# A change to a kernel

A Trainium2 kernel in raw Bass. Each change is traced through the code before it is run; then its result is given, and at the end why.

## The inputs

From the reference program:

~~~python
D_MODEL = 1024
BATCH = 1
SEQ = 1024
DEPTH = 2
CHUNK = 128
A_HEADS = 4
A_HEAD_DIM = 128
D_A = A_HEADS * A_HEAD_DIM
B_GROUPS = 4
D_B = 512
B_CONV = 3
D_IN_HYB = 2 * D_A + 3 * D_B
D_CAT = D_A + D_B
D_C = D_MODEL
C_CONV = 31
N_EXPERTS = 16
N_GROUPS = 4
EXPERTS_PER_GROUP = N_EXPERTS // N_GROUPS
TOP_K = 2
D_EXPERT = 256
N_EVEN = (DEPTH + 1) // 2
N_ODD = DEPTH // 2
N_MOD = 6
EPS = 1e-6
kernel_name = 'hybrid_sgu_shortconv_conformer_grouped_moe_adaln'
_drawn_inputs = setup_inputs
def setup_inputs(seed: int = 0) -> dict:
    key = jax.random.key(seed)
    ks = jax.random.split(key, 32)
    f32 = jnp.float32
    def nrm(k, shape, scale):
        return jax.random.normal(k, shape, f32) * scale
    d = D_MODEL
    return {
        'x': nrm(ks[0], (BATCH, SEQ, d), 1.0),
        'c': nrm(ks[1], (BATCH, d), 1.0),
        'ada_w': nrm(ks[2], (DEPTH, d, N_MOD * d), 0.5 * d ** -0.5),
        'ada_b': nrm(ks[3], (DEPTH, N_MOD * d), 0.02),
        'norm_mix_g': 1.0 + nrm(ks[4], (DEPTH, d), 0.02),
        'norm_ffn_g': 1.0 + nrm(ks[5], (DEPTH, d), 0.02),
        'hyb_w_in': nrm(ks[6], (N_EVEN, d, D_IN_HYB), d ** -0.5),
        'sgu_ln_g': 1.0 + nrm(ks[7], (N_EVEN, D_A), 0.02),
        'sgu_ln_b': nrm(ks[8], (N_EVEN, D_A), 0.02),
        'sgu_w': nrm(ks[9], (N_EVEN, A_HEADS, CHUNK, CHUNK), CHUNK ** -0.5),
        'sgu_b': 1.0 + nrm(ks[10], (N_EVEN, A_HEADS, CHUNK), 0.02),
        'sconv_w': nrm(ks[11], (N_EVEN, B_CONV, D_B), B_CONV ** -0.5),
        'hyb_w_out': nrm(ks[12], (N_EVEN, D_CAT, d), D_CAT ** -0.5),
        'conf_w1': nrm(ks[13], (N_ODD, d, 2 * D_C), d ** -0.5),
        'conf_b1': nrm(ks[14], (N_ODD, 2 * D_C), 0.02),
        'conf_dw_w': nrm(ks[15], (N_ODD, C_CONV, D_C), C_CONV ** -0.5),
        'conf_dw_b': nrm(ks[16], (N_ODD, D_C), 0.02),
        'conf_ln_g': 1.0 + nrm(ks[17], (N_ODD, D_C), 0.02),
        'conf_ln_b': nrm(ks[18], (N_ODD, D_C), 0.02),
        'conf_w2': nrm(ks[19], (N_ODD, D_C, d), D_C ** -0.5),
        'conf_b2': nrm(ks[20], (N_ODD, d), 0.02),
        'router_w': nrm(ks[21], (d, N_EXPERTS), d ** -0.5),
        'router_bias': nrm(ks[22], (N_EXPERTS,), 0.01),
        'moe_w_gate': nrm(ks[23], (DEPTH, N_EXPERTS, d, D_EXPERT), d ** -0.5),
        'moe_w_up': nrm(ks[24], (DEPTH, N_EXPERTS, d, D_EXPERT), d ** -0.5),
        'moe_w_down': nrm(ks[25], (DEPTH, N_EXPERTS, D_EXPERT, d), D_EXPERT ** -0.5),
        'final_norm_g': 1.0 + nrm(ks[26], (d,), 0.02),
    }
def setup_inputs(seed=0):
    import zlib
    import numpy as np
    out = dict(_drawn_inputs(seed))
    spreads = {}
    factors = {'sgu_ln_g': 47.125,
     'sgu_ln_b': 42.377,
     'sgu_b': 24.185,
     'conf_b1': 7.77,
     'conf_dw_b': 3.899,
     'conf_ln_g': 48.745,
     'conf_ln_b': 46.202,
     'conf_b2': 33.6,
     'final_norm_g': 21.245,
     'norm_ffn_g': 3.395}
    for name, (base, spread) in spreads.items():
        noise = np.random.default_rng([zlib.crc32(name.encode()), seed]).standard_normal(out[name].shape)
        drawn = base * np.exp(spread * noise) if base else spread * noise
        out[name] = jnp.asarray(drawn.astype(out[name].dtype))
    for name, factor in factors.items():
        out[name] = (out[name] * factor).astype(out[name].dtype)
    return out
~~~

## The kernel

This version passes the check below. Parts that the changes do not touch are left out, as marked.

~~~python
from contextlib import ExitStack
import numpy as np
import concourse.bass as bass
from concourse import mybir
F32 = mybir.dt.float32
I32 = mybir.dt.int32
U32 = mybir.dt.uint32
BF16 = mybir.dt.bfloat16
ALU = mybir.AluOpType
ACT = mybir.ActivationFunctionType
AX = mybir.AxisListType
P = 128
D = 1024
T = 1024
KC = D // P
NB = T // P
NL = 2
HT = 512
NH = 2
DA = 512
HEADS = 4
NE = 16
NG = 4
# ... lines 24 to 26 left out
CTAPS = 31
# ... lines 28 to 30 left out
MAXT = MOST + 1
EPS = 1e-6
BIG = 1e30
COL_ADAB, COL_NMIX, COL_NFFN = 0, 96, 112
COL_SC, COL_B1, COL_DWB, COL_LNG, COL_LNB, COL_C = 128, 140, 156, 164, 172, 180
COL_DW = 188
NTAB_B = 52
NDW = CTAPS * KC
NPT = COL_DW + NDW
QW = 256
# ... lines 41 to 54 left out
VORDER = [(_j, 2 * _h + _n) for _h in range(2) for _j in range(2) for _n in range(2)]
NSLOT = 8
SLOT = KC * QW
EXP = KC * 2 * FE + 2 * D
# ... lines 59 to 82 stand in the diff
    return a[n * len(a) // 4:(n + 1) * len(a) // 4]
def beside_out(p, j):
# ... lines 85 to 91 left out
def emptied(g):
    return CONSUMER[:g + 1].count(CONSUMER[g])
def trunk(nc, i, out):
    with ExitStack() as ctx:
        def sb(name, shape, dt=F32):
            return ctx.enter_context(nc.sbuf_tensor(name, shape, dt))
        def sem(name):
            return ctx.enter_context(nc.semaphore(name))
        WX = sb("WX", [P, (NEB - 1) * EXP + NB * D])
        W = WX[:, 0:(NEB - 1) * EXP]
        X = WX[:, (NEB - 1) * EXP:].rearrange("p (b d) -> p b d", b=NB)
        HTR = sb("HTR", [P, KC, T])
        R = sb("R", [P, 4, NB * DA])
        PT = sb("PT", [P, NPT])
        MC = sb("MC", [P, NL, 4, KC])
        IDENT = sb("IDENT", [P, P])
        ONES = sb("ONES", [P, P])
# ... lines 109 to 114 left out
        STACK = sb("STACK", [P, CG])
# ... lines 116 to 119 left out
        EPSC = sb("EPSC", [P, 1])
        SS = sb("SS", [P, NB])
        SD = sb("SD", [P, NB])
        RSTD = sb("RSTD", [P, NB])
# ... lines 124 to 135 left out
        def slot(n, of=NSLOT):
            return W[:, (n % of) * SLOT:(n % of + 1) * SLOT].rearrange("p (k n) -> p k n", k=KC)
        slack = NSLOT * SLOT
# ... lines 139 to 141 left out
        SIG = [W[:, slack + (1 + b) * HT:slack + (2 + b) * HT] for b in range(2)]
        at1 = NSLOT1 * SLOT
        SHIFTED = [W[:, at1 + h * SH * SW:at1 + (h + 1) * SH * SW].rearrange("p (g t) -> p g t", g=SH)
                   for h in range(NH)]
        at1 += NH * SH * SW
        TAPW = [W[:, at1 + b * MAXQ * P:at1 + (b + 1) * MAXQ * P].rearrange(
            "p (g q c) -> p g q c", g=SH, q=MAXQ) for b in range(2)]
# ... lines 149 to 154 stand in the diff
        V = r3(0, NB)
        PB = r3(1, 4)
        YC = R[:, 2:4, :].rearrange("p r (c t) -> p (r c) t", t=T)
        TABS = R[:, 1, 0:4 * P].rearrange("p (a b) -> p a b", a=4)
        CROW = R[0:KC, 1, 4 * P:5 * P]
# ... lines 160 to 166 left out
        GU = [R[:, 0, b * HT:(b + 1) * HT] for b in range(2)]
        GB0 = R[:, 1, 2 * HT:4 * HT]
# ... lines 169 to 180 stand in the diff
        SG = R[:, 1, 3 * D:3 * D + FE]
        AG = R[:, 1, 3 * D + FE:3 * D + 2 * FE]
# ... lines 183 to 192 left out
        SM = R[:, 3, 10 * ne:12 * ne]
# ... lines 194 to 205 left out
        RTF = HTR[0:1, 2, 0:2 * MAXT]
        def hv(n):
            return HTR[:, n, :]
        GBF = hv(6)
        FGB = hv(7)
        OUTS = [XN[b // 4][:, b % 4, :] for b in range(NB)]
        bank = [ctx.enter_context(nc.psum_tensor(f"bank{n}", [P, HT], F32)) for n in range(8)]
# ... lines 213 to 218 stand in the diff
        glu_dram = nc.dram_tensor("glu_scratch", (D, PADC + T), F32, kind="Internal").ap()
        xl = [sem(f"x_loaded{n}") for n in range(2)]
# ... lines 221 to 246 left out
        full = sem("main_bank_full")
        free = {"A": sem("main_bank_emptied_by_act"), "D": sem("main_bank_emptied_by_dve")}
# ... lines 249 to 251 left out
        ya_ok = sem("head_a_output_ready")
        gb_in = [sem(f"gate_rows_in{n}") for n in range(4)]
# ... lines 254 to 263 stand in the diff
        xtr2 = sem("x_piece_transposed")
        xev = sem("x_piece_evicted")
# ... lines 266 to 302 left out
        diag_ok = sem("diagonals_ready")
        cv_ps = sem("conv_half_summed")
# ... lines 305 to 318 stand in the diff
        rows = {n: i[n].rearrange("a (r q) -> (a r) q", q=P)
                for n in ("ada_b", "norm_mix_g", "norm_ffn_g", "conf_b1", "conf_dw_b", "conf_ln_g",
# ... lines 321 to 323 left out
        def on_all(v, n):
            return v.rearrange("(a n) -> a n", a=1).broadcast_to([P, n])
# ... lines 326 to 329 left out
        def wait_used(eng, at):
# ... lines 331 to 333 left out
            elif kind == "a":
                eng.wait_ge(ada_used, summed(n))
# ... lines 336 to 342 stand in the diff
        at = 0
        for name, n in (("sconv", 12), ("conf_b1", 16), ("conf_dw_b", 8), ("conf_ln_g", 8),
# ... lines 345 to 349 left out
        def _(sp):
            sp.dma_start(CROW, rows["c"]).then_inc(c_row, 16)
            for at, (kind, n) in enumerate(ITEMS):
                if at >= NSLOT:
                    wait_used(sp, at - NSLOT)
                if kind == "w":
                    src = W0[n]
                else:
                    g = ada_group(n)
                    src = cols(i["ada_w"][g // 24], (g % 24) * QW)
                sp.dma_start(slot(at), src).then_inc(ring[at % NSLOT], 16)
                if at == NSLOT:
                    sp.dma_start(X[:, 4:8, :], x_rows[:, 4:8, :]).then_inc(xl[1], 16)
                    sp.dma_start(RW[:], i["router_w"].rearrange("(k p) e -> p k e", p=P)).then_inc(small_in, 16)
                    sp.dma_start(RB[:], on_all(i["router_bias"], NE)).then_inc(small_in, 16)
            def expert(l, e, b):
# ... lines 366 to 374 left out
                sp.dma_start(wgu[:, :, 0:FE], pick(g)).then_inc(s, 16)
                sp.dma_start(wgu[:, :, FE:2 * FE], pick(u)).then_inc(s, 16)
# ... lines 377 to 382 stand in the diff
                sp.wait_ge(xn_ok, 8 * (2 * l + 2))
                sp.wait_ge(x_out[l], 16 * 4)
                expert(l, NEB - 1, NEB - 1)
                sp.wait_ge(tab_ok, l + 1)
                def after(e3):
                    done = sp.value_load(RT[0:1, bass.ds(e3 + 1, 1)], min_val=1, max_val=MAXT)
                    sp.wait_ge(dn[l], done)
# ... lines 390 to 394 left out
            sp.wait_ge(full, USED0[-1])
            sp.wait_ge(ada_fin, NADA)
            for b in range(NBROW):
                sp.wait_ge(brow_out[b], 16 * 4)
            sp.wait_ge(zeroed, 16 * (NH + 1))
            for l in range(NL):
                sp.wait_ge(y_out[l], 16)
            def reload(l, nt, b):
                if b == 0:
                    sp.wait_ge(y_out[l], nt * 16 + 16)
                sp.dma_start(X[:, b, :], xs_dram[P * b:P * b + P, :]).then_inc(x_back[b], 16)
            nt = experts(0)
            def weights1(n):
# ... lines 408 to 428 stand in the diff
                    for n in range(2):
                        weights1(n)
            dw = PT[:, COL_DW:COL_DW + NDW].rearrange("p (j c) -> p j c", c=KC)
            for g in range(SH):
                for s in range(SH):
                    j = CTAPS - 1 - SH * MAXQ + s
                    sp.dma_start(TAPC[CG * s:CG * s + CG, g, :, :],
# ... lines 436 to 449 stand in the diff
            for b in range(NB):
                sp.wait_ge(out_ok, b + 1)
                sp.dma_start(out_rows[:, b, :], OUTS[b]).then_inc(o_out, 16)
            sp.wait_ge(o_out, 16 * NB)
        @block.gpsimd
        def _(pool):
            pool.memset(IDENT[:], 0.0).then_inc(const, 1)
            pool.memset(ONES[:], 1.0).then_inc(const, 1)
            pool.memset(EPSC[:], EPS).then_inc(const, 1)
# ... lines 459 to 481 left out
            pool.dma_start(SBB.rearrange("p a b -> p (a b)"),
                           on_all(i["sgu_b"][0].rearrange("h t -> (h t)"), HEADS * P)).then_inc(sgu_in, 16)
# ... lines 484 to 487 left out
            for q in range(16):
                if q == 4:
                    for h in range(NH):
                        s = slice(HT * h, HT * h + HT)
                        pool.dma_start(xn_dram[T:T + P, s], ZERO).then_inc(zeroed, 16)
                        pool.dma_start(xs_dram[T:T + P, s], ZERO).then_inc(y_out[h], 16)
                    pool.dma_start(glu_dram.rearrange("(c p) t -> p c t", p=P)[:, :, 0:PADC],
                                   ZERO[:, 0:KC * PADC].rearrange("p (c t) -> p c t", c=KC)).then_inc(zeroed, 16)
                l, s = q // 8, (2, 5)[q // 4 % 2]
                n = 24 * l + 4 * s + q % 4
# ... lines 498 to 503 stand in the diff
                    pool.dma_start(xn_dram[P * b:P * b + P, :], XN[b // 4][:, b % 4, :]).then_inc(xn_out[l], 16)
# ... lines 505 to 542 left out
                pool.wait_ge(xg_in[l], more * 16 + 48)
# ... lines 544 to 557 stand in the diff
            act.wait_ge(c_ps, 1)
            act.activation(CAB[:], X1[:, 0:KC].unsqueeze(2).broadcast_to([P, KC, 32]),
                           ACT.Silu).then_inc(ca_ok, 1)
            steps = [0]
            def link(ins):
                steps[0] += 1
                ins.then_inc(act_ch, 1)
                act.wait_ge(act_ch, steps[0])
            def gate_rows(dst, n):
                for b in range(NBROW):
                    act.wait_ge(brow_out[b], 16 * (n + 1))
                act.dma_start(dst, on_all(g_dram[n], D)).then_inc(gb_in[n], 16)
# ... lines 570 to 578 left out
            def evict_ht(r, l, ffn, h, beside=lambda k: None):
                for k in range(0, KC, 2):
# ... lines 581 to 583 left out
                    act.activation(HTR[:, k, HT * h:HT * h + HT], TB_[0][:], ACT.Identity,
                                   bias=MC[:, l, 2 * ffn + 1, k:k + 1],
                                   scale=MC[:, l, 2 * ffn, k:k + 1]).then_inc(tev_a, 1)
            def take(g):
                act.wait_ge(full, g + 1)
                return M[g % 4]
            def experts(l):
                act.wait_ge(lg, 4 * l + 4)
                gate_rows(GBF, 2 * l + 1)
                if l == NL - 1:
                    act.dma_start(FGB, on_all(i["final_norm_g"], D)).then_inc(small_in, 16)
                def evict_tile(n_tr):
                    act.wait_ge(xtr[l], n_tr)
                    for k in range(4):
                        ins = act.activation(XT[:, k, :], TB_[0][:, k * P:(k + 1) * P], ACT.Identity,
                                             bias=MC[:, l, 3, k:k + 1], scale=MC[:, l, 2, k:k + 1])
# ... lines 600 to 603 left out
                def hidden(t):
                    act.wait_ge(gu[l], t + 1)
                    act.activation(SG, M[0][:, 0:FE], ACT.Silu).then_inc(sg_ok[l], 1)
                    evict_tile(t + 2)
# ... lines 608 to 621 stand in the diff
                    for b in (2 * p, 2 * p + 1):
                        link(act.activation(JUNK, X[:, b, :], ACT.Square, accum_out=SS[:, b:b + 1]))
                    if p % 2:
                        s = slice(2 * p - 2, 2 * p + 2)
                        act.activation(SD[:, s], SS[:, s], ACT.Sqrt, bias=EPSC[:],
                                       scale=1.0 / D).then_inc(rms_sd, 1)
                act.wait_ge(z_in, l + 1)
                act.activation(SCO, TA, ACT.Sigmoid).then_inc(sco_ok, 1)
                act.wait_ge(full, g0 + 16)
                for b in range(4, NB):
                    act.activation(XN[1][:, b % 4, :], X[:, b, :], ACT.Copy,
                                   scale=RSTD[:, b:b + 1]).then_inc(xn_ok, 1)
# ... lines 634 to 653 left out
            for n in range(8):
                act.activation(PB[:, n // 2, HT * (n % 2):HT * (n % 2) + HT],
                               take(GROUPS["cg"] + n)[:], ACT.Copy).then_inc(free["A"], 1)
            act.wait_ge(full, GROUPS["sgu"] + 8)
            act.wait_ge(free["D"], emptied(GROUPS["bg"]))
            gate_rows(GB0, 0)
            for n in range(8):
                if n >= 2:
                    act.wait_ge(ya_ok, n - 1)
                act.activation(GU[n % 2], take(GROUPS["u"] + n)[:], ACT.Gelu).then_inc(free["A"], 1)
            x_pieces(0, GROUPS["wo"])
            experts(0)
            def gate1(n):
                g = GROUPS["w1"] + 2 * n
                ct, h = w1_group(n)
                if n >= 2:
# ... lines 670 to 705 stand in the diff
                link(act.activation(JUNK, X[:, b, :], ACT.Square, accum_out=SS[:, b:b + 1]))
                act.activation(SD[:, b:b + 1], SS[:, b:b + 1], ACT.Sqrt, bias=EPSC[:],
                               scale=1.0 / D).then_inc(fin_sd, 1)
        @block.tensor
        def _(pe):
            pe.wait_ge(const, 7)
            pe.wait_ge(c_row, 16)
            pe.transpose(X1[:, 0:KC], CROW, IDENT[0:KC, 0:KC]).then_inc(c_ps, 1)
# ... lines 714 to 736 left out
            def reduce_ada(n):
# ... lines 738 to 748 left out
                dst = (X0, X1)[n % 2]
# ... lines 750 to 763 left out
            def transposes(r, h, ks=range(KC)):
                for k in ks:
# ... lines 766 to 768 left out
                    if q >= 2:
                        pe.wait_ge((tev_a, tev_d)[q % 2], q // 2)
                    for b in range(4):
                        ins = pe.transpose(TB_[q % 2][:, P * b:P * b + P],
                                           XN[h][:, b, P * k:P * k + P], IDENT[:])
                    ins.then_inc(tr, 1)
            def ht_ready(r, h):
                pe.wait_ge(tev_a, 4 * r + 4 * h + 4)
                pe.wait_ge(tev_d, 4 * r + 4 * h + 4)
            def main(g):
                if g >= 4:
                    pe.wait_ge(free[CONSUMER[g - 4]], emptied(g - 4))
                return M[g % 4]
            def product(g, lhs, rhs, kc=KC):
                dst = main(g)
                for k in range(kc):
                    ins = pe.matmul(dst[:], lhs(k), rhs(k), start=(k == 0), stop=(k == kc - 1))
                return ins.then_inc(full, 1)
# ... lines 787 to 815 left out
            def logits_by_token(l, p):
                pe.wait_ge(lev, 4 * l + p + 1)
                pe.wait_ge(quads_ok, 1)
                for n in range(2):
                    c = NE * (2 * p + n)
# ... lines 821 to 833 stand in the diff
                            router_shift(l)
                        if (p, j) in ((2, 1), (2, 2), (3, 1)):
                            logits(l, {(2, 1): 0, (2, 2): 1, (3, 1): 2}[p, j])
                        if (p, j) in ((2, 3), (3, 0), (3, 3)):
                            logits_by_token(l, {(2, 3): 0, (3, 0): 1, (3, 3): 2}[p, j])
                logits(l, 3, range(6))
                x_piece(l, 3, 3)
                logits(l, 3, (6, 7))
                logits_by_token(l, 3)
            def rows_of(g, src, w, n):
                dst = main(g)
                for b in range(2):
                    t0 = P * (2 * n + b)
# ... lines 847 to 862 left out
            def experts(l, g_last):
# ... lines 864 to 867 left out
                pe.matmul(X1[:, 0:up_to], TRIB[:], MMB.rearrange("p a b -> p (a b)"), start=True, stop=False,
                          skip_group_check=True)
# ... lines 870 to 967 left out
            for n in range(8):
                hd, h = n // 2, n % 2
                dst = main(GROUPS["sgu"] + n)
# ... lines 971 to 980 left out
            pe.wait_ge(free["D"], emptied(GROUPS["bg"] + 7))
# ... lines 982 to 985 left out
            project(GROUPS["wo"], YC, wo_item, 0, lambda p: None, beside_out)
            experts(0, GROUPS["wo"] + 15)
            keep_warm(20)
            transposes(2, 0)
            def item1(n):
# ... lines 991 to 1042 stand in the diff
            steps = [0]
            def link(ins):
                steps[0] += 1
                ins.then_inc(dch, 1)
                dve.wait_ge(dch, steps[0])
            def tt(o, a, b, op):
                return dve.tensor_tensor(o, a, b, op)
# ... lines 1050 to 1073 left out
            def ada_finish(n):
# ... lines 1075 to 1077 left out
                src = (X0, X1)[n % 2]
# ... lines 1079 to 1088 left out
                else:
                    link(tt(o, src[:, 0:2], PT[:, c0:c0 + 2], ALU.add))
                    g0 = (COL_NMIX if s == 1 else COL_NFFN) + 8 * l + 2 * h
                    dve.scalar_tensor_tensor(out=o, in0=o, scalar=1.0, in1=PT[:, g0:g0 + 2],
                                             op0=ALU.add, op1=ALU.mult).then_inc(ada_fin, 1)
            def beside(wn, n, evict=None):
                todo = beside_of(wn, n)
                for a in todo:
                    ada(a)
                if evict is not None:
                    evict()
                for a in todo:
                    ada_finish(a)
            def rms_apply(r, h):
                dve.wait_ge(rms_sd, 2 * r + h + 1)
                s = slice(4 * h, 4 * h + 4)
                link(dve.reciprocal(RSTD[:, s], SD[:, s]))
                for b in range(4 * h, 4 * h + 4):
                    dve.tensor_scalar(XN[h][:, b % 4, :], X[:, b, :], RSTD[:, b:b + 1], None,
                                      ALU.mult).then_inc(xn_ok, 1)
            def evict_ht(r, l, ffn, h, ks=range(1, KC, 2)):
                dve.wait_ge(ada_fin, NADA if r else ks[-1] + 1)
                for k in ks:
                    dve.wait_ge(tr, 8 * r + 8 * h + k + 1)
                    dve.tensor_scalar(HTR[:, k, HT * h:HT * h + HT], TB_[1][:],
                                      MC[:, l, 2 * ffn, k:k + 1], MC[:, l, 2 * ffn + 1, k:k + 1],
                                      ALU.mult, ALU.add).then_inc(tev_d, 1)
            def take(g):
                dve.wait_ge(full, g + 1)
                return M[g % 4]
# ... lines 1119 to 1303 left out
            def router_weights(l):
                dve.wait_ge(small_in, 32)
                dve.wait_ge(ada_fin, NADA)
                sh = [P, KC, NE]
# ... lines 1308 to 1311 left out
                link(tt(both, RW[:], MC[:, l, 3, :].unsqueeze(2).broadcast_to(sh), ALU.mult))
                dve.tensor_reduce(RSH[:], both.rearrange("p k e -> p e k"), AX.X, ALU.add).then_inc(rws_ok, 1)
            def router_shift(l):
                dve.wait_ge(cst_ps, l + 1)
                dve.tensor_copy(CST[:], X0[:, 0:NE]).then_inc(cst_ok, 1)
            def logits_out(l, p):
                dve.wait_ge(lg, 4 * l + p + 1)
# ... lines 1319 to 1327 stand in the diff
                        if beside(p, j) is not None:
                            ada_finish(beside(p, j))
                        if (p, j) == (1, 3):
                            router_weights(l)
                        if (p, j) == (2, 0):
                            router_shift(l)
                        if (p, j) in ((2, 1), (2, 2), (3, 1)):
                            logits_out(l, {(2, 1): 0, (2, 2): 1, (3, 1): 2}[p, j])
                        if (p, j) == (2, 3):
                            rms_apply(r, 0)
                logits_out(l, 3)
                dve.wait_ge(rms_sd, 2 * r + 2)
                link(dve.reciprocal(RSTD[:, 4:NB], SD[:, 4:NB]))
            def add_out(g, p, j, gb, tmp, b2=None):
                c, b, n = QW * j, 2 * p, j
                sh = [P, 2, QW]
# ... lines 1344 to 1346 left out
                bias = None if b2 is None else b2[:, c:c + QW].unsqueeze(1).broadcast_to(sh)
# ... lines 1348 to 1391 left out
            for n in range(8):
# ... lines 1393 to 1401 left out
                def tap(j):
                    return PT[:, COL_SC + 4 * j + c:COL_SC + 4 * j + c + 1]
# ... lines 1404 to 1408 left out
            for n in range(8):
# ... lines 1410 to 1412 left out
                beside(WBG + n // 4, n % 4,
                       lambda: tt(o, o, take(g)[:], ALU.mult).then_inc(free["D"], 1))
            for n in range(8):
                c, h = n // 2, n % 2
                o = YC[:, c, HT * h:HT * h + HT]
                def gate():
                    dve.wait_ge(free["A"], emptied(GROUPS["u"] + n))
                    tt(o, o, GU[n % 2], ALU.mult).then_inc(ya_ok, 1)
                beside(WU + n // 4, n % 4, gate)
            dve.wait_ge(gb_in[0], 16)
            project_in(GROUPS["wo"], 1, 0, GB0, TMPO, beside=beside_out)
            route(0)
            experts(0)
# ... lines 1426 to 1472 stand in the diff
            for b in range(NB):
                last_norm(b)
INPUTS = ["x", "c", "ada_w", "ada_b", "norm_mix_g", "norm_ffn_g", "hyb_w_in", "sgu_ln_g", "sgu_ln_b",
          "sgu_w", "sgu_b", "sconv_w", "hyb_w_out", "conf_w1", "conf_b1", "conf_dw_w", "conf_dw_b",
          "conf_ln_g", "conf_ln_b", "conf_w2", "conf_b2", "router_w", "router_bias", "moe_w_gate",
# ... lines 1478 to 1492 left out
~~~

## The check

Each version is built for the chip and then run in the instruction-level simulator with its race detector on. The run must end, and the outputs must be finite and agree with the reference within bounds. A version can fail by a data race, a semaphore race, a deadlock, NaN or inf, wrong values, a read of memory that it has not written, or a refusal by the build. The simulator fills memory that was never written with NaN and refuses most reads of bytes that still belong to an earlier tile.

## Change 1, to the kernel above

~~~diff
--- before.py
+++ after.py
@@ -59,24 +59,24 @@
 NEB = 4
 ITEM0 = len(ITEMS)
 NSLOT1 = 4
-NW1 = 12
+NW1 = 20
 SH = 4
 CG = P // SH
-QTAPS = [2, 2, 2, 2, 2, 2, 4, 6]
-MAXQ = max(QTAPS)
+MAXQ = 3
+NSTEP = 2 * KC
 PADC = 32
 SW = HT + SH * (MAXQ - 1)
 GROUPS = {}
 CONSUMER = []
 for _name, _who in (("v", "A" * 8), ("cg", "A" * 8), ("sgu", "D" * 8), ("hb", "D" * 8),
                     ("bg", "D" * 8), ("u", "A" * 8), ("wo", "D" * 16), ("w1", "AD" * 16),
-                    ("var", "A" * 2), ("w2", "D" * 16)):
+                    ("w2", "D" * 16)):
     GROUPS[_name] = len(CONSUMER)
     CONSUMER += list(_who)
 USED0 = [GROUPS["v"] + 6, GROUPS["v"] + 8]
 USED0 += [GROUPS[_g] + 4 * (_j + 1) for _g in ("cg", "hb", "bg", "u") for _j in range(2)]
 USED0 += [GROUPS["wo"] + 16] * 4
-USED1 = ([GROUPS["w1"] + 8 * (_j // 2 + 1) for _j in range(8)]
+USED1 = ([GROUPS["w1"] + 4 * (_j // 2 + 1) for _j in range(16)]
          + [GROUPS["w2"] + 16] * 4)
 def beside_of(wn, n):
     a = BESIDE[wn]
@@ -149,6 +149,13 @@
         at1 += 2 * MAXQ * P
         TAPC = W[:, at1:at1 + SH * MAXQ * KC].rearrange("p (g q c) -> p g q c", g=SH, q=MAXQ)
         ZERO = W[:, slack + 3 * HT:slack + 4 * HT]
+        at1 += SH * MAXQ * KC
+        GB1 = W[:, at1:at1 + D]
+        B2B = W[:, at1 + D:at1 + 2 * D]
+        MUB = W[:, at1 + 2 * D:at1 + 2 * D + HT]
+        PART = W[:, at1 + 2 * D + HT:at1 + 2 * D + 2 * HT]
+        TMP1 = [W[:, slack:slack + HT], ZERO]
+        RSB = [TMP1[0], SIG[0]]
         def r3(n, a):
             return R[:, n, :].rearrange("p (a b) -> p a b", a=a)
         XN = [r3(0, 4), r3(2, 4)]
@@ -169,12 +176,6 @@
         TMPO = [R[:, 1, b * HT:(b + 1) * HT] for b in range(2)]
         GT = R[:, 0:2, :].rearrange("p r (c t) -> p (r c) t", t=T)
         CV = YC
-        MUB = [R[:, 0, b * HT:(b + 1) * HT] for b in range(2)]
-        SQ = [R[:, 0, (2 + b) * HT:(3 + b) * HT] for b in range(2)]
-        RSB = [R[:, 0, (4 + b) * HT:(5 + b) * HT] for b in range(2)]
-        GB1 = R[:, 1, 0:D]
-        B2B = R[:, 1, D:2 * D]
-        TMP1 = [R[:, 1, 2 * D + b * HT:2 * D + (b + 1) * HT] for b in range(2)]
         XG = R[:, 1, 0:D]
         XT = R[:, 1, D:2 * D].rearrange("p (k t) -> p k t", k=KC)
         YS = R[:, 1, 2 * D:3 * D]
@@ -213,6 +214,7 @@
         M = bank[0:4]
         TB_ = bank[4:6]
         X0, X1 = bank[6], bank[7]
+        LNP, LNT = (TB_[0], X0), (TB_[1], X1)
         xn_dram = nc.dram_tensor("xn_scratch", (T + P, D), F32, kind="Internal").ap()
         xs_dram = nc.dram_tensor("xsum_scratch", (T + P, D), F32, kind="Internal").ap()
         g_dram = nc.dram_tensor("gate_scratch", (4, D), F32, kind="Internal").ap()
@@ -254,10 +256,15 @@
         dch = sem("dve_step")
         act_ch = sem("act_step")
         conv_ok = sem("conv_ready")
-        cen_ok = sem("centred")
+        ln_ps = sem("ln_quarters_summed")
+        ln_part = sem("ln_quarters_evicted")
+        ln_tot = sem("ln_totals_summed")
+        mub_ok = sem("mean_ready")
+        cen_ok = [sem(f"centred{h}") for h in range(NH)]
         sq1_ok = sem("squares_ready")
-        sq1_used = sem("squares_used")
-        nrm_ok = sem("normalised")
+        dev_ok = sem("deviation_ready")
+        rsb_ok = sem("inverse_deviation_ready")
+        nrm_ok = [sem(f"normalised{h}") for h in range(NH)]
         z_ok = sem("z_ready")
         quads_ok = sem("quadrant_sums_made")
         xpj = sem("x_piece_updated")
@@ -305,14 +312,13 @@
         tapc_in = sem("tap_columns_loaded")
         glu_out = sem("glu_half_stored")
         sh_in = [sem(f"shifted_half_loaded{h}") for h in range(NH)]
-        mu_ps = sem("mean_summed")
         def cols(w, c0):
             return w.rearrange("(k p) n -> p k n", p=P)[:, :, c0:c0 + QW]
         w_in, w_out = i["hyb_w_in"][0], i["hyb_w_out"][0]
         W0 = [cols(w_in, sec * DA + h * QW) for sec in (1, 3, 4, 2, 0) for h in range(2)]
         W0 += [cols(w_out, h * QW) for h in range(4)]
         w1, w2 = i["conf_w1"][0], i["conf_w2"][0]
-        W1 = [cols(w1, part * D + h * QW) for h in range(4) for part in (1, 0)]
+        W1 = [cols(w1, part * D + h * QW) for _ in range(NH) for h in range(4) for part in (1, 0)]
         W1 += [cols(w2, h * QW) for h in range(4)]
         x_rows = i["x"][0].rearrange("(b p) d -> p b d", p=P)
         out_rows = out[0].rearrange("(b p) d -> p b d", p=P)
@@ -336,7 +342,7 @@
             else:
                 eng.wait_ge(full, USED0[n])
         def w1_group(n):
-            return (n % 2, n // 2) if n < 4 else (n // 2, n % 2)
+            return n % KC, n // KC
         block = ctx.enter_context(nc.Block())
         TABLES = [(TABS[0:96, 0, :], rows["ada_b"]), (TABS[96:112, 0, :], rows["norm_mix_g"]),
                   (TABS[112:128, 0, :], rows["norm_ffn_g"])]
@@ -377,6 +383,8 @@
                 sp.dma_start(wd, pick(dw)).then_inc(s, 16)
             def experts(l):
                 for e in range(NEB - 1):
+                    if e == NEB - 2:
+                        sp.wait_ge(xpj, 16 * (l + 1))
                     expert(l, e, e)
                 sp.wait_ge(xg_in[l], 16)
                 sp.wait_ge(xtr2, 16 * (l + 1))
@@ -408,21 +416,21 @@
                 if n >= NSLOT1:
                     sp.wait_ge(full, USED1[n - NSLOT1])
                 sp.dma_start(slot(n, NSLOT1), W1[n]).then_inc(ring[n % NSLOT1], 16)
-            def shifted_half(c, h):
-                n = [n for n in range(16) if w1_group(n) == (c, h)][0]
+            def shifted_half(n):
+                c, h = w1_group(n)
                 sp.wait_ge(free["D"], emptied(GROUPS["w1"] + 2 * n + 1))
                 t0 = PADC + HT * h
                 sp.dma_start(glu_dram[P * c:P * c + P, t0:t0 + HT],
                              GT[:, c, HT * h:HT * h + HT]).then_inc(glu_out, 16)
-                sp.wait_ge(glu_out, 16 * (2 * c + h + 1))
-                if c >= 1:
-                    sp.wait_ge(cv_ps, 2 * (c - 1) + h + 1)
-                back = SH * QTAPS[c]
+                sp.wait_ge(glu_out, 16 * (n + 1))
+                if n >= 2:
+                    sp.wait_ge(cv_ps, n - 1)
+                back = SH * MAXQ
                 for s in range(SH):
                     src = bass.AP(tensor=glu_dram.tensor, offset=P * c * (PADC + T) + t0 - back + s,
                                   ap=[[PADC + T, CG], [CG * (PADC + T), SH], [1, HT + back - SH]])
-                    sp.dma_start(SHIFTED[h][CG * s:CG * s + CG, :, 0:HT + back - SH], src
-                                 ).then_inc(sh_in[h], 16)
+                    sp.dma_start(SHIFTED[n % 2][CG * s:CG * s + CG, :, 0:HT + back - SH], src
+                                 ).then_inc(sh_in[n % 2], 16)
             for b in range(NB):
                 reload(0, nt, b)
                 if b == 3:
@@ -436,14 +444,13 @@
                                  dw[CG * g:CG * g + CG, j:j + SH * (MAXQ - 1) + 1:SH, :]).then_inc(tapc_in, 16)
             for n in range(2, NSLOT1):
                 weights1(n)
-            for c in range(KC):
-                for h in range(NH):
-                    shifted_half(c, h)
-                if c % 2 and NSLOT1 + c < NW1:
-                    weights1(NSLOT1 + c - 1)
-                    weights1(NSLOT1 + c)
+            for n in range(NSTEP):
+                shifted_half(n)
+                if n % 2 and NSLOT1 + n < NW1:
+                    weights1(NSLOT1 + n - 1)
+                    weights1(NSLOT1 + n)
             sp.wait_ge(full, USED1[-1])
-            sp.wait_ge(free["D"], emptied(GROUPS["var"] - 1))
+            sp.wait_ge(free["D"], emptied(GROUPS["w1"] + 31))
             nt = experts(1)
             for b in range(NB):
                 reload(1, nt, b)
@@ -498,6 +505,10 @@
                 pool.wait_ge(ada_fin, n + 1)
                 pool.dma_start(g_dram[q // 4:q // 4 + 1, q % 4 * QW:(q % 4 + 1) * QW], BROW[q % NBROW]
                                ).then_inc(brow_out[q % NBROW], 16)
+            def centre0():
+                pool.wait_ge(mub_ok, 1)
+                for k in range(KC):
+                    pool.tensor_tensor(CV[:, k, 0:HT], CV[:, k, 0:HT], MUB, ALU.subtract).then_inc(cen_ok[0], 1)
             for l in range(NL):
                 for b in range(NB):
                     pool.wait_ge(xn_ok, 8 * (2 * l + 1) + b + 1)
@@ -544,14 +555,18 @@
                 if l == 0:
                     pool.wait_ge(tapc_in, 16 * SH * SH)
                     pool.wait_ge(quads_ok, 1)
-                    for c in range(KC):
-                        if c >= 2:
-                            pool.wait_ge(cv_ps, 2 * (c - 1))
-                        sh = [P, SH, QTAPS[c], CG]
-                        pool.tensor_tensor(TAPW[c % 2][:, :, 0:QTAPS[c], :],
-                                           STACK[:].unsqueeze(1).unsqueeze(1).broadcast_to(sh),
-                                           TAPC[:, :, MAXQ - QTAPS[c]:, c].unsqueeze(3).broadcast_to(sh),
+                    for n in range(NSTEP):
+                        if n == 12:
+                            centre0()
+                        if n >= 2:
+                            pool.wait_ge(cv_ps, n - 1)
+                        sh = [P, SH, MAXQ, CG]
+                        pool.tensor_tensor(TAPW[n % 2], STACK[:].unsqueeze(1).unsqueeze(1).broadcast_to(sh),
+                                           TAPC[:, :, :, n % KC].unsqueeze(3).broadcast_to(sh),
                                            ALU.mult).then_inc(diag_ok, 1)
+                    pool.wait_ge(rsb_ok, 1)
+                    for k in range(KC):
+                        pool.tensor_tensor(CV[:, k, 0:HT], CV[:, k, 0:HT], RSB[0], ALU.mult).then_inc(nrm_ok[0], 1)
         @block.scalar
         def _(act):
             act.dma_start(X[:, 0:4, :], x_rows[:, 0:4, :]).then_inc(xl[0], 16)
@@ -608,14 +623,16 @@
                 hidden(0)
                 with act.Fori(1, nt) as t:
                     hidden(t)
-            def x_pieces(l, g0):
+            def x_pieces(l, g0, beside=lambda p, j: None):
                 for p in range(4):
                     for j in range(4):
+                        beside(p, j)
                         q = 16 * l + 4 * p + j
                         act.wait_ge(xtr2, q + 1)
                         act.activation(HTR[:, 2 * j:2 * j + 2, 2 * P * p:2 * P * (p + 1)],
                                        TB_[q % 2][:].rearrange("p (k t) -> p k t", k=2),
                                        ACT.Copy).then_inc(xev, 1)
+                    beside(p, 4)
                     act.wait_ge(xpj, 16 * l + 4 * p + 4)
                     act.dma_start(xs_dram[2 * P * p:2 * P * (p + 1), :].rearrange("(b q) d -> q b d", q=P),
                                   X[:, 2 * p:2 * p + 2, :]).then_inc(x_out[l], 16)
@@ -670,36 +687,61 @@
                     act.wait_ge(free["D"], emptied(g - 3))
                 act.activation(SIG[n % 2], take(g)[:], ACT.Sigmoid,
                                bias=PT[:, COL_B1 + KC + ct:COL_B1 + KC + ct + 1]).then_inc(free["A"], 1)
+            def squares_of(h):
+                return HTR[:, :, HT * h:HT * h + HT]
+            def quarters_out(h, v):
+                act.wait_ge(ln_ps, 2 * h + v + 1)
+                act.activation(PART, LNP[h][:], ACT.Copy).then_inc(ln_part, 1)
+            def mean_out(h):
+                act.wait_ge(ln_tot, 2 * h + 1)
+                act.activation(MUB, LNT[h][:], ACT.Copy, scale=1.0 / (CG * D)).then_inc(mub_ok, 1)
+            def squares(h):
+                for k in range(KC):
+                    act.wait_ge(cen_ok[h], k + 1)
+                    act.activation(squares_of(h)[:, k, :], CV[:, k, HT * h:HT * h + HT],
+                                   ACT.Square).then_inc(sq1_ok, 1)
+            def deviation(h):
+                act.wait_ge(ln_tot, 2 * h + 2)
+                act.activation(RSB[h], LNT[h][:], ACT.Sqrt, bias=EPSC[:],
+                               scale=1.0 / (CG * D)).then_inc(dev_ok, 1)
+            def swish(h):
+                s = slice(HT * h, HT * h + HT)
+                for k in range(KC):
+                    act.wait_ge(nrm_ok[h], k + 1)
+                    act.activation(CV[:, k, s], CV[:, k, s], ACT.Silu,
+                                   bias=PT[:, COL_LNB + k:COL_LNB + k + 1],
+                                   scale=PT[:, COL_LNG + k:COL_LNG + k + 1]).then_inc(z_ok, 1)
             rms_sums(2, 0)
             evict_ht(2, 1, 0, 0)
             rms_sums(2, 1)
-            for n in range(16):
-                if n == 2:
+            gate_rows(GB1, 2)
+            act.dma_start(B2B, on_all(i["conf_b2"][0], D)).then_inc(gb_in[2], 16)
+            for n in range(NSTEP):
+                if n == 4:
                     evict_ht(2, 1, 0, 1)
                 gate1(n)
-            act.wait_ge(conv_ok, KC)
-            gate_rows(GB1, 2)
-            act.dma_start(B2B, on_all(i["conf_b2"][0], D)).then_inc(gb_in[2], 16)
-            for h in range(NH):
-                s = slice(HT * h, HT * h + HT)
-                for k in range(KC):
-                    act.wait_ge(cen_ok, KC * h + k + 1)
-                    m = KC * h + k - 2
-                    if m >= 0 and m % KC < KC - 1:
-                        act.wait_ge(sq1_used, (KC - 1) * (m // KC) + m % KC + 1)
-                    elif m >= 0:
-                        act.wait_ge(full, GROUPS["var"] + m // KC + 1)
-                    act.activation(SQ[k % 2], CV[:, k, s], ACT.Square).then_inc(sq1_ok, 1)
-                act.activation(RSB[h], take(GROUPS["var"] + h)[:], ACT.Sqrt, bias=EPSC[:],
-                               scale=1.0 / D).then_inc(free["A"], 1)
-            for h in range(NH):
-                s = slice(HT * h, HT * h + HT)
-                for k in range(KC):
-                    act.wait_ge(nrm_ok, KC * h + k + 1)
-                    act.activation(CV[:, k, s], CV[:, k, s], ACT.Silu,
-                                   bias=PT[:, COL_LNB + k:COL_LNB + k + 1],
-                                   scale=PT[:, COL_LNG + k:COL_LNG + k + 1]).then_inc(z_ok, 1)
-            x_pieces(1, GROUPS["w2"])
+                if n == 10:
+                    quarters_out(0, 0)
+                if n == 11:
+                    mean_out(0)
+                if n == 12:
+                    squares(0)
+                if n == 13:
+                    quarters_out(0, 1)
+                if n == 14:
+                    deviation(0)
+            swish(0)
+            def second_half(p, j):
+                if (p, j) == (0, 2):
+                    quarters_out(1, 0)
+                    mean_out(1)
+                    squares(1)
+                if (p, j) == (0, 4):
+                    quarters_out(1, 1)
+                    deviation(1)
+                if (p, j) == (1, 0):
+                    swish(1)
+            x_pieces(1, GROUPS["w2"], second_half)
             experts(1)
             for b in range(NB):
                 act.wait_ge(x_back[b], 32)
@@ -821,13 +863,14 @@
                     ins = pe.matmul(X1[:, c:c + NE], L4[p % 2][:, P * n:P * n + P], QUADS, start=True,
                                     stop=True)
                 ins.then_inc(lt_ps, 1)
-            def project(g0, src, item, l, ready, beside=lambda p, j: None):
+            def project(g0, src, item, l, ready, beside=lambda p, j: None, behind=lambda p, j: None):
                 for p in range(4):
                     ready(p)
                     for j in range(4):
                         rows_of(g0 + 4 * p + j, src, item(j), p)
                         if beside(p, j) is not None:
                             reduce_ada(beside(p, j))
+                        behind(p, j)
                         if p or j:
                             x_piece(l, *divmod(4 * p + j - 1, 4))
                         if (p, j) == (2, 0):
@@ -991,52 +1034,63 @@
                 before = len(range(n % NSLOT1, ITEM0, NSLOT))
                 pe.wait_ge(ring[n % NSLOT1], 16 * (before + n // NSLOT1 + 1))
                 return slot(n, NSLOT1)
-            def conv_taps(c):
-                pe.wait_ge(diag_ok, c + 1)
-                if c >= 1:
-                    pe.wait_ge(conv_ok, c)
-                nq = QTAPS[c]
-                for h in range(NH):
-                    pe.wait_ge(sh_in[h], 16 * SH * (c + 1))
-                    for q in range(nq):
-                        for g in range(SH):
-                            ins = pe.matmul((X0, X1)[h][CG * g:CG * g + CG, :], TAPW[c % 2][:, g, q, :],
-                                            SHIFTED[h][:, g, SH * q:SH * q + HT],
-                                            start=(q == 0), stop=(q == nq - 1))
-                    ins.then_inc(cv_ps, 1)
-            def mean(c):
-                pe.wait_ge(conv_ok, c + 1)
-                if c == 0:
+            def conv_taps(n):
+                pe.wait_ge(diag_ok, n + 1)
+                if n >= 2:
+                    pe.wait_ge(conv_ok, n - 1)
+                pe.wait_ge(sh_in[n % 2], 16 * SH * (n // 2 + 1))
+                for q in range(MAXQ):
+                    for g in range(SH):
+                        ins = pe.matmul((X0, X1)[n % 2][CG * g:CG * g + CG, :], TAPW[n % 2][:, g, q, :],
+                                        SHIFTED[n % 2][:, g, SH * q:SH * q + HT],
+                                        start=(q == 0), stop=(q == MAXQ - 1))
+                ins.then_inc(cv_ps, 1)
+            def quarter_sums(h, of):
+                for k in range(KC):
+                    c = CG * (k % SH)
+                    ins = pe.matmul(LNP[h][c:c + CG, :], ONES[:, 0:CG], of(k), start=(k < SH), stop=(k >= SH))
+                ins.then_inc(ln_ps, 1)
+            def mean_quarters(h):
+                pe.wait_ge(conv_ok, KC * h + KC)
+                if h == 0:
                     pe.wait_ge(tev_a, 8 * 2)
                     pe.wait_ge(tev_d, 8 * 2)
-                for h in range(NH):
-                    ins = pe.matmul(TB_[h][:], ONES[:], CV[:, c, HT * h:HT * h + HT],
-                                    start=(c == 0), stop=(c == KC - 1), skip_group_check=True)
-                return ins
-            for n in range(16):
+                quarter_sums(h, lambda k: CV[:, k, HT * h:HT * h + HT])
+            def square_quarters(h):
+                pe.wait_ge(sq1_ok, KC * h + KC)
+                quarter_sums(h, lambda k: HTR[:, k, HT * h:HT * h + HT])
+            def total(h, v):
+                pe.wait_ge(ln_part, 2 * h + v + 1)
+                pe.matmul(LNT[h][:], ONES[:], PART, start=True, stop=True).then_inc(ln_tot, 1)
+            for n in range(NSTEP):
                 c, h = w1_group(n)
-                if n == 2:
+                if n == 4:
                     transposes(2, 1)
                 ht_ready(2, h)
                 for part in range(2):
-                    w = item1(2 * (c // 2) + part)
+                    w = item1(2 * (4 * h + c // 2) + part)
                     cols_of(GROUPS["w1"] + 2 * n + part, w, 2 * (c % 2) + h)
-                if n >= 3 and n % 2:
-                    m = n // 2 - 1
-                    conv_taps(m)
-                    if m:
-                        mean(m - 1)
-            conv_taps(KC - 1)
-            mean(KC - 2)
-            mean(KC - 1).then_inc(mu_ps, 1)
-            for h in range(NH):
-                dst = main(GROUPS["var"] + h)
-                for k in range(KC):
-                    pe.wait_ge(sq1_ok, KC * h + k + 1)
-                    ins = pe.matmul(dst[:], ONES[:], SQ[k % 2], start=(k == 0), stop=(k == KC - 1))
-                    ins.then_inc(*((sq1_used, 1) if k < KC - 1 else (full, 1)))
-            project(GROUPS["w2"], CV, lambda j: item1(8 + j), 1,
-                    lambda p: pe.wait_ge(z_ok, KC * (p // 2) + KC))
+                if n >= 1:
+                    conv_taps(n - 1)
+                if n == 9:
+                    mean_quarters(0)
+                if n == 10:
+                    total(0, 0)
+                if n == 12:
+                    square_quarters(0)
+                if n == 13:
+                    total(0, 1)
+            def second_half(p, j):
+                if (p, j) == (0, 1):
+                    conv_taps(NSTEP - 1)
+                if (p, j) == (0, 2):
+                    mean_quarters(1)
+                    total(1, 0)
+                if (p, j) == (1, 0):
+                    square_quarters(1)
+                    total(1, 1)
+            project(GROUPS["w2"], CV, lambda j: item1(16 + j), 1,
+                    lambda p: pe.wait_ge(z_ok, KC * (p // 2) + KC), behind=second_half)
             experts(1, GROUPS["w2"] + 15)
         @block.vector
         def _(dve):
@@ -1319,9 +1373,10 @@
                 if p >= 2:
                     dve.wait_ge(lt_ps, 4 * l + p - 1)
                 dve.tensor_copy(L4[p % 2], X0[:, 0:2 * P]).then_inc(lev, 1)
-            def project_in(g0, r, l, gb, tmp, b2=None, beside=lambda p, j: None):
+            def project_in(g0, r, l, gb, tmp, b2=None, beside=lambda p, j: None, before=lambda p, j: None):
                 for p in range(4):
                     for j in range(4):
+                        before(p, j)
                         if beside(p, j) is not None:
                             ada(beside(p, j))
                         add_out(g0 + 4 * p + j, p, j, gb, tmp, b2)
@@ -1426,47 +1481,57 @@
             rms_apply(2, 0)
             evict_ht(2, 1, 0, 0)
             rms_apply(2, 1)
-            for n in range(16):
+            def taps(n):
+                c, h = w1_group(n)
+                o, p = CV[:, c, HT * h:HT * h + HT], GT[:, c, :]
+                def tap(j):
+                    return PT[:, COL_DW + KC * j + c:COL_DW + KC * j + c + 1]
+                link(dve.tensor_scalar(o, p[:, HT * h:HT * h + HT], tap(CTAPS - 1),
+                                       PT[:, COL_DWB + c:COL_DWB + c + 1], ALU.mult, ALU.add))
+                for d in range(SH * MAXQ + 1, CTAPS):
+                    t0 = 0 if h else d
+                    link(dve.scalar_tensor_tensor(out=o[:, t0:HT], in0=p[:, HT * h + t0 - d:HT * h + HT - d],
+                                                  scalar=tap(CTAPS - 1 - d), in1=o[:, t0:HT],
+                                                  op0=ALU.mult, op1=ALU.add))
+            def conv_in(n):
+                c, h = w1_group(n)
+                o = CV[:, c, HT * h:HT * h + HT]
+                dve.wait_ge(cv_ps, n + 1)
+                tt(o, o, (X0, X1)[n % 2][:], ALU.add).then_inc(conv_ok, 1)
+            def inverse_deviation(h):
+                dve.wait_ge(dev_ok, h + 1)
+                dve.reciprocal(RSB[h], RSB[h]).then_inc(rsb_ok, 1)
+            for n in range(NSTEP):
                 c, h = w1_group(n)
                 g = GROUPS["w1"] + 2 * n + 1
-                if n == 2:
+                if n == 4:
                     evict_ht(2, 1, 0, 1)
                 dve.wait_ge(free["A"], emptied(g - 1))
                 dve.scalar_tensor_tensor(out=GT[:, c, HT * h:HT * h + HT], in0=take(g)[:],
                                          scalar=PT[:, COL_B1 + c:COL_B1 + c + 1],
                                          in1=SIG[n % 2], op0=ALU.add, op1=ALU.mult).then_inc(free["D"], 1)
-                if h == 0:
-                    continue
                 dve.wait_ge(free["D"], emptied(g))
-                o, p = CV[:, c, :], GT[:, c, :]
-                def tap(j):
-                    return PT[:, COL_DW + KC * j + c:COL_DW + KC * j + c + 1]
-                link(dve.tensor_scalar(o, p, tap(CTAPS - 1), PT[:, COL_DWB + c:COL_DWB + c + 1],
-                                       ALU.mult, ALU.add))
-                for d in range(SH * QTAPS[c] + 1, CTAPS):
-                    link(dve.scalar_tensor_tensor(out=o[:, d:T], in0=p[:, 0:T - d],
-                                                  scalar=tap(CTAPS - 1 - d), in1=o[:, d:T],
-                                                  op0=ALU.mult, op1=ALU.add))
-                dve.wait_ge(cv_ps, 2 * c + 1)
-                tt(o[:, 0:HT], o[:, 0:HT], X0[:], ALU.add)
-                dve.wait_ge(cv_ps, 2 * c + 2)
-                tt(o[:, HT:T], o[:, HT:T], X1[:], ALU.add).then_inc(conv_ok, 1)
-            dve.wait_ge(conv_ok, KC)
-            dve.wait_ge(mu_ps, 1)
-            for h in range(NH):
-                s = slice(HT * h, HT * h + HT)
-                link(dve.tensor_scalar(MUB[h], TB_[h][:], 1.0 / D, None, ALU.mult))
-                for k in range(KC):
-                    tt(CV[:, k, s], CV[:, k, s], MUB[h], ALU.subtract).then_inc(cen_ok, 1)
-            for h in range(NH):
-                s = slice(HT * h, HT * h + HT)
-                dve.wait_ge(free["A"], emptied(GROUPS["var"] + h))
-                link(dve.reciprocal(RSB[h], RSB[h]))
-                dve.wait_ge(cen_ok, KC * h + KC)
-                for k in range(KC):
-                    tt(CV[:, k, s], CV[:, k, s], RSB[h], ALU.mult).then_inc(nrm_ok, 1)
+                if n == KC:
+                    conv_in(n - 1)
+                if n == 14:
+                    inverse_deviation(0)
+                taps(n)
+                if n >= 1 and n != KC:
+                    conv_in(n - 1)
+            def second_half(p, j):
+                if (p, j) == (0, 2):
+                    conv_in(NSTEP - 1)
+                if (p, j) == (0, 3):
+                    dve.wait_ge(mub_ok, 2)
+                    for k in range(KC):
+                        tt(CV[:, k, HT:T], CV[:, k, HT:T], MUB, ALU.subtract).then_inc(cen_ok[1], 1)
+                if (p, j) == (1, 1):
+                    inverse_deviation(1)
+                    dve.wait_ge(rsb_ok, 2)
+                    for k in range(KC):
+                        tt(CV[:, k, HT:T], CV[:, k, HT:T], RSB[1], ALU.mult).then_inc(nrm_ok[1], 1)
             dve.wait_ge(gb_in[2], 32)
-            project_in(GROUPS["w2"], 3, 1, GB1, TMP1, B2B)
+            project_in(GROUPS["w2"], 3, 1, GB1, TMP1, B2B, before=second_half)
             route(1)
             experts(1)
             dve.wait_ge(small_in, 48)
~~~

### Trace

1. Hunks in order.
 - Constants: `NW1 = 20`, `MAXQ = 3`, `NSTEP = 16`, the "var" groups removed, and `USED1` now 16 + 4 entries.
 - W views: GB1, B2B, MUB, TMP1 and RSB move from R into W, and PART is new there.
 - Banks: `LNP, LNT = (TB_[0], X0), (TB_[1], X1)`.
 - Semaphores: new ln_*, mub_ok, dev_ok and rsb_ok; per-half cen_ok and nrm_ok; sq1_used and mu_ps removed.
 - W1 list and `w1_group`: `return n % KC, n // KC`.
 - SP: a wait on xpj before expert 2; shifted_half per step n.
 - Pool: centre0, TAPW per step, normalising of half 0.
 - Act: x_pieces gets `beside`; LN evictions, squares and swish per half.
 - PE: project gets `behind`; conv_taps per step; quarter sums and totals.
 - DVE: `before`, then taps, conv_in and inverse_deviation per step.

2. Space in W. FE is 256 if W ends where ZERO ends: EXP = 4096 + 2048 = 6144, so W = 18432 elements. slack = 8*2048 = 16384, and ZERO ends at 18432. at1 starts at 8192. SHIFTED takes 2*4*520 = 4160 (to 12352), TAPW 2*384 (to 13120), TAPC 96 (to 13216). GB1 runs to 14240, B2B to 15264, MUB to 15776 and PART to 16288, below 16384. It fits, and none of these overlaps TMP1[0] at 16384.

3. Does an expert load of layer 1 overwrite GB1 or TMP1 while add_out still uses them? Experts 0 and 1 cover 0 to 12288, behind `sp.wait_ge(full, USED1[-1])`. Expert 2 covers 12288 to 18432, behind `sp.wait_ge(xpj, 16 * (l + 1))`, which counts the sixteen pieces. This closes.

4. RSB[0] is TMP1[0]. Pool reads it for the half 0 normalising, and DVE writes TMP1 from w2 group 0 on. Group 0 waits z_ok 8, which waits nrm_ok[0] 8, so the Pool reads come first. RSB[1] is SIG[0], last read by the gate of n=14. deviation(1) needs ln_tot 4, which needs conv_ok 16, which is later. Both close.

5. Order of halves and aliasing of R. `w1_group` now gives n=0..7 as (0..7, 0) and n=8..15 as (0..7, 1). The second half's transposes move to `if n == 4: transposes(2, 1)`. They read `XN[h][:, b, P * k:P * k + P]` with h=1. `XN = [r3(0, 4), r3(2, 4)]`, so XN[1] is R[:, 2, 0:4096], block b at 1024*b. `CV = YC` and YC is R[:, 2:4, :] with t=1024, so CV[:, c] for c=0..3 is R[:, 2, 1024c : 1024c+1024]. Thus CV[:, c, 0:512] is the first 512 columns of XN[1] block c.

6. Who writes CV early? The old code did `if h == 0: continue`, and its first h=1 step was n=2, after transposes(2, 1). The new loop calls `taps(n)` from n=0. taps(0) writes `o`, which is R[:, 2, 0:512]; taps(1) writes 1024:1536, taps(2) 2048:2560 and taps(3) 3072:3584. DVE makes all four writes before its `evict_ht(2, 1, 0, 1)` at n=4.

7. Does anything order taps against the PE reads? At n=3 PE runs conv_taps(2): `if n >= 2: pe.wait_ge(conv_ok, n - 1)` asks conv_ok 1. DVE raises that in conv_in(0), after taps(1). So taps(0) and taps(1) are finished and XN[1] blocks 0 and 1 already hold convolution sums when the transpose reads them: wrong input for tokens 512 up.

8. taps(2) and taps(3). conv_taps(2) also waits sh_in, which follows only the gate of n=2 (free["D"]) through SP, and the gate stands in front of taps(2). Nothing PE waits for before transposes(2, 1) covers taps(2). In the other direction, DVE at n=2 waits only free["A"], full, its own link steps and cv_ps 2, none of which follows the transposes. PE's k=0 transpose of block 2 reads R[:, 2, 2048:2176] while taps(2), eighteen linked operations (one tensor_scalar and d = 13..30) over 512 columns, writes 2048:2560. A read and a write of the same bytes on two engines are left unordered. The Trainium skill's architecture overview states that engines run in parallel and synchronise only through semaphores. The later waits on tev_d inside transposes concern the TB_ banks and come after the k=0 and k=1 reads. This stands as a data race.

9. PSUM of the LN part. mean_quarters(0) writes TB_[0] after `pe.wait_ge(tev_a, 8 * 2)` and tev_d. mean_quarters(1) writes X0 after conv_ok 16, so conv_in(14) has read it; total(1, 0) writes X1 after conv_in(15). PART is rewritten by quarters_out(h, v) only after a later ln_ps, which PE raises behind the preceding total. In quarter_sums each strip has start at k<4 and stop at k>=4. These close.

10. Waits between PE and Act in w2. PE at (0, 2) runs `behind(p, j)`: mean_quarters(1), then total(1, 0), whose wait is ln_part 3. Only afterwards does it issue x_piece(0, 1). Act at (0, 1) waits `xtr2, q + 1` = 18, which is piece (0, 1). Its quarters_out(1, 0), the third ln_part, stands at the top of (0, 2), after that wait. PE waits for Act and Act for PE: a cycle. x_piece's body is left out, but `xtr2, 16 * (l + 1)` after sixteen pieces fits one increment per piece. This is a deadlock, in w2, after all of w1.

11. HTR as squares buffer. squares(0) writes columns 0:512 of HTR once centring has begun, behind cen_ok[0]. centre0 waits mub_ok 1, which follows conv_ok 8, and the w1 groups of half 0 precede mean_quarters(0) on PE. The half 1 products read columns 512 up. No conflict.

12. Weighing. Two faults stand. The unordered access between transposes(2, 1) and taps(2) or taps(3) on R[:, 2] arises at w1 steps 2 to 4, on every schedule without an ordering semaphore. The ln_part and xtr2 cycle is certain too, but is reached only in w2. Wrong values from taps(0) and taps(1) would be seen only in an output, which the cycle prevents. The race is met first, so the forecast is a data race, with the hang next.

Verdict before the run: it fails with a data race (chance of passing: 3 in 100).

### Result

The version failed with a data race.

~~~text
RaceCondition: Single-core race (core 0)
READ(R) without proper synchronization with prior op WRITE(R) which is DVE instruction #911, but this READ is only synchronized with DVE instructions through #891.
Prior Instruction I-6448 : DVE TensorTensor wait:S[conv_half_summed]>=2 out=[dt.float32@R_set+9216:[[16384, 128], [1, 512]]] in=[dt.float32@R_set+9216:[[16384, 128], [1, 512]], dt.float32@bank7_set:[[512, 128], [1, 512]]] op=AluOpType.add  update:S[conv_ready]++1
Current Instruction I-3582 :  PE Matmult out=[dt.float32@bank4_set+128:[[512, 128], [1, 128]]] in=[dt.float32@IDENT_set:[[128, 128], [1, 128]], dt.float32@R_set+9216:[[16384, 128], [1, 128]]] start_tensor_calc=True stop_tensor_calc=True is_transpose=True tile_size=(128, 128) tile_position=(0, 0) 
~~~

## Trying a fix

Steps 6 to 8 found it: offset 9216 is CV[:, 1, 0:512] and XN[1] block 1, written by conv_in(1) (#911) beside the k=0 transpose into bank4+128; cover ends at #891. Transposing must precede taps(0). Step 10's cycle is mended too: pieces before `behind`.

~~~diff
--- before.py
+++ after.py
@@ -718,5 +718,5 @@
             act.dma_start(B2B, on_all(i["conf_b2"][0], D)).then_inc(gb_in[2], 16)
             for n in range(NSTEP):
-                if n == 4:
+                if n == 0:
                     evict_ht(2, 1, 0, 1)
                 gate1(n)
@@ -871,7 +871,7 @@
                         if beside(p, j) is not None:
                             reduce_ada(beside(p, j))
-                        behind(p, j)
                         if p or j:
                             x_piece(l, *divmod(4 * p + j - 1, 4))
+                        behind(p, j)
                         if (p, j) == (2, 0):
                             router_shift(l)
@@ -1065,5 +1065,5 @@
             for n in range(NSTEP):
                 c, h = w1_group(n)
-                if n == 4:
+                if n == 0:
                     transposes(2, 1)
                 ht_ready(2, h)
@@ -1505,5 +1505,5 @@
                 c, h = w1_group(n)
                 g = GROUPS["w1"] + 2 * n + 1
-                if n == 4:
+                if n == 0:
                     evict_ht(2, 1, 0, 1)
                 dve.wait_ge(free["A"], emptied(g - 1))
~~~

DVE's eviction of k=7 waits for the last transpose of XN[1] before taps(0), so every CV write follows those reads. All three engines move together, and no transposing wait needs a w1 step. With pieces issued first, Act reaches quarters_out(1, 0) after piece (0, 1) and quarters_out(1, 1) after piece (0, 3), so ln_part 3 and 4 arrive. The left-out body of x_piece and unseen aliases in R remain the risk; a pass is likely. Chance of passing: 77 in 100.

The patched version passed the check.

The run confirms that the race is gone and that no cycle is left; no chip ran the patched version. The patch cures the fault. It puts the second half's transposes and evictions in front of w1 step 0, where change 1 had them after step 3. The move of `behind` was not tested alone, so step 10's cycle is recounted but not proven by a run. "No transposing wait needs a w1 step" guessed at left-out lines of `transposes`.

## Why change 1 failed

Engines are ordered only by semaphores (the Trainium skill's architecture overview), so a view's last reader has to finish before an alias's first write. The old `if h == 0: continue` kept convolution writes behind the transposes; `taps(n)` from n=0 lost that.

A chip is harmed: by this code `taps(0)` and `taps(1)` destroy the transposes' input on every schedule.

The trace in hindsight. Steps 5 to 8 decided it. Step 8 is false in "eighteen linked operations (one tensor_scalar and d = 13..30)": d alone gives 18, so there are 19. Its list of what DVE waits for at n=2 also leaves out `dve.wait_ge(free["D"], emptied(g))`; that is a wait for DVE's own gate, which does not follow the transposes either. The message names `conv_in(1)` on block 1, not the sibling pair `taps(2)` on block 2; step 7 covered `taps(1)` but missed that later add.

The cycle of step 10 recounts correctly (`ln_part` 3 against `xtr2` 18), but the failing run stopped before it. Step 10 missed a like cycle: PE at (1, 0) waits for `ln_part` 4 in front of piece (0, 3), and Act waits for that piece before `quarters_out(1, 1)` at (0, 4). In the patched version, each piece is issued ahead of `behind`, which removes both.

FE = 256 in step 2 and one increment per x_piece in step 10 rested on left-out lines.

To carry over. When a change moves a write to a buffer earlier or an older read of it later, expand every view of that memory to element offsets and check that the program orders each older read before the first write that overlaps its bytes.
